# Two-layer decoder: retention, block attention, gated branches, feed-forward, prompt and decode

A Trainium2 kernel in raw Bass, and a series of changes to it. Each change is traced through the code, then its result is given.

Five engines run separate programs over `DEPTH` layers, ordered only by semaphores. SP loads weight units into two `RAW` slots; ACT and DVE split each unit into `WH` and `WL`, marked by `hi_ready` and `lo_ready`, and PE multiplies the high and low parts of weights and activations into PSUM. Each projection result is a tile: its last matmul increments `tile_done`, and the engine that empties its bank increments `tile_free`, whose seed lets PE run two tiles ahead. Between the projection phases come prompt attention, paged decode attention through `PG` and `KTT`, and retention, with buffers such as `QK`, `PR`, `PT` and `KTT` laid over the same SBUF bytes. Thresholds are cumulative, offset per layer by constants such as `lay * NT`.

## The inputs

The reference program's inputs, by name, type and shape:

~~~text
x_prompt: float32 [1, 512, 1024]
x_sample: float32 [8, 4, 1024]
cache_k: float32 [2, 80, 128, 8, 64]
cache_v: float32 [2, 80, 128, 8, 64]
state_ret: float32 [2, 8, 4, 128, 256]
page_table: int32 [8, 8]
g_mix: float32 [2, 1024]
w_in: float32 [2, 1024, 6656]
w_br_ret: float32 [2, 1024, 1024]
w_br_att: float32 [2, 512, 1024]
w_out: float32 [2, 1024, 1024]
g_ffn: float32 [2, 1024]
w_gu: float32 [2, 1024, 5632]
w_down: float32 [2, 2816, 1024]
g_final: float32 [1024]
~~~

## The kernel

This version passes the check below. Parts that the changes do not touch are left out, as marked.

~~~python
from contextlib import ExitStack, contextmanager
import numpy as np
import concourse.bass as bass
from concourse import mybir
F32 = mybir.dt.float32
F32R = mybir.dt.float32r
I32 = mybir.dt.int32
ALU = mybir.AluOpType
ACT = mybir.ActivationFunctionType
AX = mybir.AxisListType.X
P = 128
D_MODEL, SEQ, DEPTH = 1024, 512, 2
DEC_B, DEC_L, PAST, PAGE = 8, 4, 1024, 128
R_HEADS, R_DK, R_DV = 4, 128, 256
M_HEADS, M_DH, M_BLOCK = 8, 64, 256
D_FF = 2816
EPS = 1e-6
NS = DEC_B * DEC_L
N = SEQ + NS
HALF = N // 2
KT = D_MODEL // P
FT = D_FF // P
TT = SEQ // P + 1
ROWS = [P] * (TT - 1) + [NS]
UC = 256
N_PAGES = PAST // PAGE
GRP = 4
NG = DEC_B // GRP
BIG = 1e30
M_SCALE = M_DH ** -0.5
LOG_G = np.log1p(-np.exp2(-5.0 - np.arange(R_HEADS, dtype=np.float32))).astype(np.float32)
G_CHUNK = [float(x) for x in np.exp(LOG_G * np.float32(P))]
G_STEP = [float(x) for x in np.exp(LOG_G * np.float32(DEC_L))]
PHASES = [("mqk", 4, 20), ("mv", 2, 10), ("rqk", 4, 20), ("rv", 4, 20), ("rg", 4, 8), ("br_ret", 8, 16),
          ("br_att", 8, 16), ("out", 4, 8), ("gu", 22, 44), ("down", 16, 8)]
U0, T0, _u, _t = {}, {}, 0, 0
for _n, _a, _b in PHASES:
    U0[_n], T0[_n] = _u, _t
    _u, _t = _u + _a, _t + _b
NU, NT = _u, _t
NX = 4 * KT + FT
X0 = {"rg": KT, "br_att": 2 * KT, "out": 3 * KT, "gu": 4 * KT, "down": 4 * KT + FT}
S0N = {"rg": 0, "br_ret": KT, "br_att": 2 * KT, "gu": 3 * KT}
V0N = {"rg": 0, "br_att": KT, "gu": 2 * KT}
NSIG, NVAL = 3 * KT + FT, 2 * KT + FT
C_MQ, C_MV, C_RQ, C_RV, C_RG, C_GR, C_GA = 3072, 4096, 0, 1024, 2048, 4608, 5632
CA_PARTS = [("causal", P), ("dect", 4 * P), ("qdt", 4 * P), ("cosr", TT * 64), ("sinr", TT * 64),
            ("cosm", TT * 32), ("sinm", TT * 32), ("kdec", 4), ("kdecs", 4), ("own", NG * NS), ("headm", 8),
            ("sel", 16), ("seqm", 8), ("qds", 128), ("decs", 128), ("rank", 4)]
CA, _c = {}, 0
for _n, _w in CA_PARTS:
    CA[_n] = (_c, _w)
    _c += _w
NCA = _c
def shape_constants():
    f = np.float32
    t = np.zeros((P, NCA), f)
    def put(name, a):
        a = np.asarray(a, f)
        t[:a.shape[0], CA[name][0]:CA[name][0] + CA[name][1]] = a.reshape(a.shape[0], -1)
# ... lines 61 to 93 left out
    def __init__(self, eng, sem):
        self.eng, self.sem, self.base, self.n = eng, sem, 0, 0
    def mark(self, ins):
        ins.then_inc(self.sem, 1)
        self.n += 1
    def wait(self):
        self.eng.wait_ge(self.sem, self.base + self.n)
    def hold(self):
        hold(self.eng, self.sem, self.base + self.n)
    @contextmanager
    def loop(self, count, each):
        base, n = self.base, self.n
        with self.eng.Fori(0, count) as i:
            self.base, self.n = base + n + i * each, 0
            yield i
            assert self.n == each, f"marks in the loop: {self.n}, not {each}"
        self.base, self.n = base, n + count * each
IDLE = []
def hold(eng, sem, value):
    if isinstance(value, int):
        return eng.wait_ge(sem, value)
    with eng.register() as count:
        eng.reg_mov(count, value)
        eng.wait_ge(IDLE[0], 0)
        eng.wait_ge(sem, count)
def build(nc, x_prompt, x_sample, cache_k, cache_v, state_ret, page_table, g_mix, w_in, w_br_ret, w_br_att,
# ... lines 120 to 123 left out
    def at(name, shape, dt=F32, off=None):
        size = 4 * int(np.prod(shape[1:]))
        if off is None:
            off, top[0] = top[0], top[0] + (size + 31) // 32 * 32
        assert off + size <= 229344, (name, off + size)
        return nc.alloc_sbuf_tensor_at(name, shape, dt, offset=off)
    def sem(name):
        return ctx.enter_context(nc.semaphore(name))
    XT = at("XT", [P, KT, N])
    XH, XL = at("XH", [P, KT, N], F32R), at("XL", [P, KT, N], F32R)
    RAW = at("RAW", [P, 2, 8 * UC])
    WH, WL = at("WH", [P, 2, 8 * UC], F32R), at("WL", [P, 2, 8 * UC], F32R)
    FIX = at("FIX", [P, 2 * P])
    IDENT, ONES = FIX[:, 0:P], FIX[:, P:2 * P]
    GT = at("GT", [P, 40])
    RSTDB = at("RSTDB", [P, N])
    EA = at("EA", [P, 2, N])
    EB = at("EB", [P, 2, N])
    SM = at("SM", [P, 96])
    RT, RTK, VAR = SM[:, 0:5], SM[:, 5:10], SM[:, 10:15]
    MX, NM, RSUM, RINV = SM[:, 16:18], SM[:, 18:20], SM[:, 20:22], SM[:, 22:24]
    SSQ, RMS, RRS = SM[:, 24:28], SM[:, 28:32], SM[:, 32:36]
    BS, BM, PEN, BIAS, EQ = SM[:, 40:44], SM[:, 44:49], SM[:, 50:54], SM[:, 54:59], SM[:, 60:64]
    T1A, ES, SRI, MHALF = SM[:, 64:66], SM[:, 68:73], SM[:, 74:75], SM[:, 80:85]
    PTAB = at("PTAB", [1, DEC_B * N_PAGES], I32)
    XS = EA[:, 0, 0:512].rearrange("p (a c) -> p a c", a=2)
    RO1, RO2 = EA[:, 1, 0:256], EA[:, 1, 256:512]
    IND, QD = EA[:, 0, 0:512], EA[:, 1, 0:512]
    DIAG = EA[:].rearrange("p a n -> p (a n)")[:, 0:TT * P].rearrange("p (t c) -> p t c", t=TT)
    R0 = top[0]
    AH, AL = at("AH", [P, FT, N], F32R, R0), at("AL", [P, FT, N], F32R, R0 + FT * N * 4)
    CL = at("CL", [P, NCA], F32, R0)
    R1 = R0 + NCA * 4 + 32 & ~31
    MOH, MOL = at("MOH", [P, 4, N], F32R, R1), at("MOL", [P, 4, N], F32R, R1 + 16 * N)
    GREG = R1 + 32 * N
    G1 = at("G1", [P, KT, N], F32, GREG)
    ROREG = GREG + 4 * KT * N
    ROH, ROL = at("ROH", [P, KT, N], F32R, ROREG), at("ROL", [P, KT, N], F32R, ROREG + 4 * KT * N)
    o = GREG
    MT = at("MT", [P, 8, N], F32, o); o += 32 * N
    MV = at("MV", [P, TT, 512], F32, o); o += TT * 2048
    PG = at("PG", [P, 2, GRP, 512], F32, o); o += GRP * 4096
    QK = at("QK", [P, TT, 1024], F32, o)
    PR = at("PR", [P, 2, 512], F32, o)
    PT = at("PT", [P, 2, 4, 512], F32, o + 4096)
    KTT = at("KTT", [P, GRP, 4, P], F32, o); o += GRP * 2048
    SP_ = at("SP_", [P, PAST + NS], F32, o); o += 4 * (PAST + NS)
    PTS = at("PTS", [P, 9, P], F32, o); o += 9 * 512
    QB = at("QB", [P, 4, 256], F32, o); o += 4096
    OS = at("OS", [P, 512], F32, o)
    RQ = at("RQ", [P, TT, 512], F32, GREG)
    ROT = G1
    o = ROREG
    RTT = at("RTT", [P, 8, N], F32, o); o += 32 * N
    RK = at("RK", [P, TT, 512], F32, o)
    QM = at("QM", [P, 4, 256], F32, o)
    KM = at("KM", [P, 2, 512], F32, o + 4096); o += TT * 2048
    RV = at("RV", [P, TT, 1024], F32, o)
    S0 = at("S0", [P, 2, 4, 256], F32, o)
    SN = at("SN", [P, 2, 4, 256], F32, o + 8192); o += TT * 4096
    ST = at("ST", [P, 4, 256], F32, o)
    XIN = at("XIN", [P, TT, D_MODEL], F32, GREG)
    GIN = at("GIN", [40, P], F32, GREG + TT * 4096)
    YO = at("YO", [P, 2, D_MODEL], F32, GREG)
    PS = ctx.enter_context(nc.psum_tensor("PS", [P, 8, 512], F32))
    def cl(name, rows=P):
        a, w = CA[name]
        return CL[0:rows, a:a + w]
# ... lines 192 to 205 left out
    page_in = [sem("page_in0"), sem("page_in1")]
    qb_ready, kt_done, kt_act, kt_dve, sc_done = (sem(s) for s in ("qb_ready", "kt_done", "kt_act", "kt_dve", "sc_done"))
    sel_ready, e_done, pts_done, pts_act, pts_dve = (sem(s) for s in ("sel_ready", "e_done", "pts_done", "pts_act", "pts_dve"))
    pvs_page, os_ready, mos_done, mos_hi, mos_lo = (sem(s) for s in ("pvs_page", "os_ready", "mos_done", "mos_hi", "mos_lo"))
# ... lines 210 to 219 left out
    def diag(t, row):
        a = t[:, 0, 0:4]
        return bass.AP(a.tensor, a.offset + 0, [list(a.ap[0]), [256, 4], [36, 8], [1, 4]])
    @block.sync
    def _(sp):
# ... lines 225 to 230 left out
        with sp.Fori(0, DEPTH) as lay:
            def unit(u, slot, parts):
                sp.wait_ge(lo_ready, lay * NU + u + 1)
                for dst, src in parts:
                    sp.dma_start(dst, src).then_inc(landed[slot], 16)
            def rows(w, k0, k):
                return w[bass.ds(lay, 1), k0 * P:(k0 + k) * P, :].rearrange("o (k p) c -> p (o k) c", p=P)
            def full(u, slot, w, k, col):
                dst = RAW[:, slot, 0:k * UC].rearrange("p (k c) -> p k c", c=UC)
                h = k // 2
                unit(u, slot, [(dst[:, 0:h], rows(w, 0, h)[:, :, bass.ds(col, UC)]),
                               (dst[:, h:k], rows(w, h, h)[:, :, bass.ds(col, UC)])])
            def run(name, w, col, count, skip=0):
                with sp.Fori(0, count) as i:
                    for j in range(2):
                        full(U0[name] + skip + 2 * i + j, j, w, KT, col + (2 * i + j) * UC)
            run("mqk", w_in, C_MQ, 2)
            run("mv", w_in, C_MV, 1)
            run("rqk", w_in, C_RQ, 2)
            run("rv", w_in, C_RV, 2)
            run("rg", w_in, C_RG, 2)
            with sp.Fori(0, 4) as i:
                full(U0["br_ret"] + 2 * i, 0, w_in, KT, C_GR + i * UC)
                full(U0["br_ret"] + 2 * i + 1, 1, w_br_ret, KT, i * UC)
            with sp.Fori(0, 4) as i:
                full(U0["br_att"] + 2 * i, 0, w_in, KT, C_GA + i * UC)
                full(U0["br_att"] + 2 * i + 1, 1, w_br_att, 4, i * UC)
            run("out", w_out, 0, 2)
            with sp.Fori(0, FT // 2) as i:
                for j in range(2):
                    dst = RAW[:, j, :].rearrange("p (k c) -> p k c", c=UC)
                    src = rows(w_gu, 0, KT)
                    col = (2 * i + j) * P
                    unit(U0["gu"] + 2 * i + j, j, [(dst[:, :, 0:P], src[:, :, bass.ds(col, P)]),
                                                   (dst[:, :, P:UC], src[:, :, bass.ds(col + D_FF, P)])])
            with sp.Fori(0, KT) as m:
                for j in range(2):
                    dst = RAW[:, j, 0:11 * P].rearrange("p (k c) -> p k c", c=P)
                    src = rows(w_down, 11 * j, 11)[:, :, bass.ds(m * P, P)]
                    unit(U0["down"] + 2 * m + j, j, [(dst[:, 0:6], src[:, 0:6]), (dst[:, 6:11], src[:, 6:11])])
        for t in range(TT):
            sp.wait_ge(o_scaled, DEPTH * 5 + t + 1)
            n = ROWS[t]
            dst = y_prompt[0, t * P:(t + 1) * P, :] if t < TT - 1 else y_sample.rearrange("b l d -> (b l) d")
            sp.dma_start(dst, YO[0:n, t % 2, :]).then_inc(y_out, 16)
            if t < TT - 2:
                sp.wait_ge(y_out, 16 * (t + 1))
        sp.wait_ge(y_out, 16 * TT)
    @block.gpsimd
    def _(pool):
        pool.dma_start(PTAB[:], page_table.rearrange("b n -> (b n)").unsqueeze(0)).then_inc(ptab_in, 16)
        pool.memset(MHALF, -0.5).then_inc(mhalf_set, 1)
        pool.wait_ge(mhalf_set, 1)
        pool.memset(SM[:, 87:88], 0.0).then_inc(tile_free, 2)
        pool.memset(SM[:, 88:89], 0.0).then_inc(rot_free, 2)
        hold(pool, ptab_in, 16)
        def norm(count):
            hold(pool, nvar, count)
            pool.tensor_tensor(RT, VAR, MHALF, ALU.pow).then_inc(nrt, 1)
        norm(1)
        with pool.Fori(0, DEPTH) as lay:
            hold(pool, tile_done, lay * NT)
            pool.dma_start(CL[:], consts_layer).then_inc(cl_in, 16)
            def page_quad(r):
                g, kv, p = r // 16, r % 16 // 8, r % 8
                if r >= 2:
                    q = r - 2
                    qg, qkv, qp = q // 16, q % 16 // 8, q % 8
                    if qkv == 0:
                        hold(pool, kt_done, lay * 64 + 4 * (qg * 8 + qp + 1))
                    else:
                        hold(pool, pvs_page, lay * 16 + qg * 8 + qp + 1)
                for b in range(GRP):
                    e = (g * GRP + b) * N_PAGES + p
                    page = pool.value_load(PTAB[0:1, e:e + 1], min_val=0, max_val=cache_k.shape[1] - 1)
                    src = (cache_k, cache_v)[kv][bass.ds(lay, 1), bass.ds(page, 1)]
                    pool.dma_start(PG[:, r % 2, b, :], src.rearrange("o n p h d -> p (o n h d)"))\
                        .then_inc(page_in[r % 2], 16)
            page_quad(0)
            page_quad(1)
# ... lines 311 to 313 left out
            pool.dma_start(k_sample[bass.ds(lay, 1)].rearrange("o b l h d -> (o b l) (h d)"),
                           QK[0:NS, TT - 1, 512:1024]).then_inc(kv_out, 16)
            hold(pool, tile_free, lay * NT + T0["rqk"] + 2)
            pool.dma_start(v_prompt[bass.ds(lay, 1)].rearrange("o b (t p) h d -> p (o b t) (h d)", p=P),
                           MV[:, 0:TT - 1, :]).then_inc(kv_out, 16)
# ... lines 319 to 349 left out
    def _(pe):
        def norm(count):
            pe.wait_ge(sq_added, 8 * count)
            for t, n in enumerate(ROWS):
                last = pe.matmul(PS[0:n, 4, t:t + 1], EB[:, 1, t * P:t * P + n], ONES[:, 0:1], start=True, stop=True)
            last.then_inc(nsum, 1)
            pe.wait_ge(ndiag, count)
            for t in range(TT - 1):
                pe.matmul(PS[:, 5, t * P:(t + 1) * P], ONES, DIAG[:, t, :], start=True, stop=True)
            pe.matmul(PS[:, 6, 0:NS], ONES[0:NS, :], DIAG[0:NS, TT - 1, 0:NS], start=True, stop=True).then_inc(nbc, 1)
# ... lines 360 to 372 left out
        with pe.Fori(0, DEPTH) as lay:
            def split_ready(u):
                pe.wait_ge(lo_ready, lay * NU + u + 1 + 2)
            def token_tiles(u, slot, n0):
                split_ready(u)
                wh = WH[:, slot, :].rearrange("p (k c) -> p k c", c=UC)
                wl = WL[:, slot, :].rearrange("p (k c) -> p k c", c=UC)
                for t, n in enumerate(ROWS):
                    tile = n0 + t
                    bank = 2 * ((slot * TT + t) % 2)
                    pe.wait_ge(tile_free, lay * NT + tile + 1)
                    for k in range(KT):
                        a, b = XH[:, k, t * P:t * P + n], XL[:, k, t * P:t * P + n]
                        pe.matmul(PS[0:n, bank, 0:UC], a, wh[:, k], start=k == 0, stop=False)
                        pe.matmul(PS[0:n, bank, 0:UC], a, wl[:, k], start=False, stop=False)
                        last = pe.matmul(PS[0:n, bank, 0:UC], b, wh[:, k], start=False, stop=k == KT - 1)
                    last.then_inc(tile_done, 1)
            def feature_tile(tile, pair, slot, cols, c0, kts, rhs, first=True, final=True):
                wh = WH[:, slot, 0:len(kts) * cols].rearrange("p (k c) -> p k c", c=cols)
                wl = WL[:, slot, 0:len(kts) * cols].rearrange("p (k c) -> p k c", c=cols)
                hi, lo = rhs
                if first:
                    pe.wait_ge(tile_free, lay * NT + tile + 1)
                for i, k in enumerate(kts):
                    for a, w, x in ((0, wh, hi), (1, wh, lo), (2, wl, hi)):
# ... lines 398 to 402 left out
                if final:
                    last.then_inc(tile_done, 1)
                return last
            def unit2(u, slot, tile, kts, rhs):
                split_ready(u)
                feature_tile(tile, 0, slot, UC, 0, kts, rhs)
                feature_tile(tile + 1, 1, slot, UC, P, kts, rhs)
            def transposes(srcs, base):
                for j, src in enumerate(srcs):
                    if j >= 2:
                        done = tr_act if j % 2 == 0 else tr_dve
                        pe.wait_ge(done, lay * 8 + base // 2 + j // 2)
                    for t, n in enumerate(ROWS):
                        bank = 4 + 2 * (j % 2) + (t == TT - 1)
                        dst = PS[:, bank, t * P:(t + 1) * P] if t < TT - 1 else PS[:, bank, 0:NS]
                        last = pe.transpose(dst, src[0:n, t], IDENT[0:n, 0:n])
                    last.then_inc(tr_done, 1)
                pe.wait_ge(tr_act, lay * 8 + base // 2 + 4)
                pe.wait_ge(tr_dve, lay * 8 + base // 2 + 4)
            with pe.Fori(0, 3) as i:
                for j in range(2):
                    token_tiles(2 * i + j, j, (2 * i + j) * TT)
            pe.wait_ge(rot_free, lay * 40 + 22)
            transposes([QK[:, :, j * P:(j + 1) * P] for j in range(8)], 0)
            pe.wait_ge(tile_free, lay * NT + T0["rqk"] + 2)
            def scores(n):
                h, t = divmod(n, 4)
                r = slice(64 * (h % 2), 64 * (h % 2) + 64)
                if n >= 2:
                    pe.wait_ge(s_exp, lay * 32 + n - 1)
                pe.matmul(PS[:, 4 + n % 2, 0:(t + 1) * P], MT[r, h // 2, t * P:(t + 1) * P],
                          MT[r, 4 + h // 2, 0:(t + 1) * P], start=True, stop=True).then_inc(s_done, 1)
            scores(0)
            for n in range(32):
                h, t = divmod(n, 4)
                if n + 1 < 32:
                    scores(n + 1)
                pe.wait_ge(s_prob, lay * 32 + n + 1)
                if n >= 2:
                    pe.wait_ge(pt_evac, lay * 32 + n - 1)
# ... lines 443 to 459 left out
            for g in range(NG):
                if g:
                    pe.wait_ge(mos_lo, lay * 2 + g)
                for p in range(N_PAGES):
# ... lines 464 to 475 left out
                    for hp in range(4):
                        for b in range(GRP):
                            last = pe.matmul(PS[32 * b:32 * b + 32, 4 + p // 4, (p % 4) * P:(p % 4 + 1) * P],
                                             QB[:, hp, (g * GRP + b) * 32:(g * GRP + b + 1) * 32],
                                             KTT[:, b, hp, :], start=hp == 0, stop=hp == 3)
                    last.then_inc(sc_done, 1)
                for hp in range(4):
                    for b in range(GRP):
                        last = pe.matmul(PS[32 * b:32 * b + 32, 6, 0:NS],
                                         QB[:, hp, (g * GRP + b) * 32:(g * GRP + b + 1) * 32],
                                         MT[:, 4 + hp, SEQ:N], start=hp == 0, stop=hp == 3)
                last.then_inc(sc_done, 1)
                pe.wait_ge(e_done, lay * 2 + g + 1)
                for p in range(N_PAGES):
# ... lines 490 to 514 left out
            transposes([RQ[:, :, j * P:(j + 1) * P] for j in range(4)]
                       + [RK[:, :, j * P:(j + 1) * P] for j in range(4)], 8)
            pe.wait_ge(tile_free, lay * NT + T0["rg"] + 2)
            def inner(c):
                if c:
                    pe.wait_ge(in_masked, lay * 5 + c)
                for h in range(R_HEADS):
                    last = pe.matmul(PS[:, 4, h * P:(h + 1) * P], RTT[:, 4 + h, c * P:(c + 1) * P],
                                     RTT[:, h, c * P:(c + 1) * P], start=True, stop=True)
                last.then_inc(in_done, 1)
# ... lines 525 to 542 left out
            def turn(c):
                pe.wait_ge(o_scaled, lay * 5 + c + 1)
                if c:
                    pe.wait_ge(ot_act, lay * 5 + c)
                    pe.wait_ge(ot_dve, lay * 5 + c)
                for j in range(8):
                    last = pe.transpose(PS[:, j // 4, (j % 4) * P:(j % 4 + 1) * P], RV[:, c, j * P:(j + 1) * P], IDENT)
                last.then_inc(ot_done, 1)
# ... lines 551 to 594 left out
            with pe.Fori(0, 2) as i:
                for j in range(2):
                    unit2(U0["rg"] + 2 * i + j, j, T0["rg"] + 4 * i + 2 * j, kk, x)
            for name, rhs, ks in (("br_ret", (ROH, ROL), kk), ("br_att", (MOH, MOL), kk[:4])):
                hold(pe, x_lo, lay * NX + 16)
                with pe.Fori(0, 4) as i:
                    unit2(U0[name] + 2 * i, 0, T0[name] + 4 * i, kk, x)
                    unit2(U0[name] + 2 * i + 1, 1, T0[name] + 4 * i + 2, ks, rhs)
            hold(pe, x_lo, lay * NX + 24)
            with pe.Fori(0, 2) as i:
                for j in range(2):
                    unit2(U0["out"] + 2 * i + j, j, T0["out"] + 4 * i + 2 * j, kk, (ROH, ROL))
            norm(2 * lay + 2)
            with pe.Fori(0, FT // 2) as i:
                for j in range(2):
                    unit2(U0["gu"] + 2 * i + j, j, T0["gu"] + 4 * i + 2 * j, kk, x)
            hold(pe, x_lo, lay * NX + 54)
            with pe.Fori(0, KT // 2) as i:
                for m in range(2):
                    for j in range(2):
                        u, tile = U0["down"] + 4 * i + 2 * m + j, T0["down"] + 2 * i + m
                        split_ready(u)
                        last = feature_tile(tile, m, j, P, 0, range(11 * j, 11 * j + 11), (AH, AL), j == 0, j == 1)
# ... lines 618 to 629 left out
    def _(act):
        def x_parts(m, gcol, ready, squared):
            hold(act, *ready)
            act.activation(XH[:, m, :], XT[:, m, :], ACT.Copy, scale=GT[:, gcol])
            hold(act, sq_added, squared)
            act.activation(EB[:, 0, :], XT[:, m, :], ACT.Square).then_inc(hi_val, 1)
# ... lines 636 to 638 left out
        with act.Fori(0, DEPTH) as lay:
            def split(u, slot, n, prev):
                act.wait_ge(landed[slot], (lay * NU // 2 + u // 2 + 1) * 32 if isinstance(u, int)
                            else lay * (NU * 16) + u * 16 + (32 - 16 * slot))
                act.wait_ge(*prev)
                act.activation(WH[:, slot, 0:n], RAW[:, slot, 0:n], ACT.Copy).then_inc(hi_ready, 1)
            def ahead(name, i, j, per, n=8 * UC):
                split(2 * i + (U0[name] + j + 1), (j + 1) % 2, n,
                      (tile_done, lay * NT + T0[name] + per * j + i * (2 * per)))
            def done(tile):
                act.wait_ge(tile_done, lay * NT + tile + 1)
            def rotated_tiles(name, i, j, scale, r0):
                for t, n in enumerate(ROWS):
                    tile = i * (2 * TT) + (T0[name] + j * TT + t)
                    bank = (j * TT + t) % 2
                    done(tile)
                    act.wait_ge(rot_free, lay * 40 + i * (2 * TT) + (r0 + j * TT + t + 1))
                    act.activation(XS[0:n, bank, :], PS[0:n, 2 * bank, 0:UC], ACT.Copy,
                                   scale=scale[0:n, t:t + 1]).then_inc(tile_free, 1)
            def value_tiles(name, i, j, dst):
                for t, n in enumerate(ROWS):
                    hold(act, tile_done, lay * NT + i * (2 * TT) + (T0[name] + j * TT + t + 1))
                    act.activation(dst[0:n, t, bass.ds(i * (2 * UC) + j * UC, UC)], PS[0:n, 2 * ((j * TT + t) % 2), 0:UC],
                                   ACT.Copy, scale=RT[0:n, t:t + 1]).then_inc(tile_free, 1)
            def copy_transposes(dst, base):
                for j in range(0, 8, 2):
                    act.wait_ge(tr_done, lay * 16 + base + j + 1)
                    act.activation(dst[:, j, 0:SEQ], PS[:, 4, :], ACT.Copy)
                    act.activation(dst[:, j, SEQ:N], PS[:, 5, 0:NS], ACT.Copy).then_inc(tr_act, 1)
            split(0, 0, 8 * UC, (tile_done, lay * NT))
            act.wait_ge(ndiag, 2 * lay + 1)
            with act.Fori(0, 2) as i:
                for j in range(2):
                    ahead("mqk", i, j, TT)
                    rotated_tiles("mqk", i, j, RT, 0)
            for j in range(2):
                ahead("mv", 0, j, TT)
                value_tiles("mv", 0, j, MV)
            copy_transposes(MT, 0)
            def exp(n):
                w = (n % 4 + 1) * P
                act.wait_ge(s_max, lay * 32 + n + 1)
                if n >= 2:
                    act.wait_ge(pt_done, lay * 32 + n - 1)
                act.activation(PR[:, n % 2, 0:w], PS[:, 4 + n % 2, 0:w], ACT.Exp, bias=NM[:, n % 2:n % 2 + 1],
                               scale=M_SCALE, accum_out=RSUM[:, n % 2:n % 2 + 1]).then_inc(s_exp, 1)
            act.wait_ge(kv_out, lay * 64 + 64)
            exp(0)
            for n in range(32):
                h, t = divmod(n, 4)
                if n + 1 < 32:
                    exp(n + 1)
                act.wait_ge(pt_done, lay * 32 + n + 1)
                act.activation(PT[:, h % 2, 0:t + 1, t * P:(t + 1) * P],
                               PS[:, 6 * (1 - n % 2), 0:(t + 1) * P].rearrange("p (k c) -> p k c", c=P),
                               ACT.Copy).then_inc(pt_evac, 1)
                if t == 3 and h % 2:
                    hp = h // 2
                    act.wait_ge(pv_done, lay * 4 + hp + 1)
                    act.activation(MOH[:, hp, 0:SEQ], PS[:, 1 + 6 * (hp % 2), :], ACT.Copy).then_inc(mo_hi, 1)
            for g in range(NG):
                for p in range(N_PAGES):
                    q = g * 8 + p
                    for b in (0, 2):
                        act.wait_ge(kt_done, lay * 64 + 4 * q + b + 1)
                        act.wait_ge(sc_done, lay * 18 + 9 * g + p)
                        act.activation(KTT[:, b, :, :], PS[:, b, :].rearrange("p (k c) -> p k c", c=P),
                                       ACT.Copy).then_inc(kt_act, 1)
                act.wait_ge(sel_ready, lay * 2 + g + 1)
                for k in range(4):
                    act.activation(SP_[:, k * 256:(k + 1) * 256], PS[:, 4 + k // 2, (k % 2) * 256:(k % 2 + 1) * 256],
                                   ACT.Exp, bias=BIAS[:, k:k + 1], scale=M_SCALE, accum_out=ES[:, k:k + 1])
                act.activation(SP_[:, PAST:PAST + NS], PS[:, 6, 0:NS], ACT.Exp, bias=BIAS[:, 4:5], scale=M_SCALE,
                               accum_out=ES[:, 4:5]).then_inc(e_done, 1)
                act.wait_ge(pts_done, lay * 4 + 2 * g + 1)
                act.activation(PTS[:, 0:4, :], PS[:, 0, :].rearrange("p (k c) -> p k c", c=P), ACT.Copy)\
                    .then_inc(pts_act, 1)
                act.wait_ge(mos_done, lay * 2 + g + 1)
                act.activation(MOH[:, :, SEQ + 16 * g:SEQ + 16 * (g + 1)],
                               PS[:, 3, 0:64].rearrange("p (k c) -> p k c", c=16), ACT.Copy).then_inc(mos_hi, 1)
            for j in range(2):
                ahead("rqk", 0, j, TT)
                rotated_tiles("rqk", 0, j, RT, 20)
            for j in range(2):
# ... lines 723 to 740 left out
            def out_turned(c):
                act.wait_ge(ot_done, lay * 5 + c + 1)
                act.activation(ROT[:, 0:4, c * P:(c + 1) * P], PS[:, 0, :].rearrange("p (k c) -> p k c", c=P),
                               ACT.Copy).then_inc(ot_act, 1)
# ... lines 745 to 754 left out
            def sig(tile, dst, src, e):
                act.wait_ge(tile_free, lay * NT + tile + 3)
                act.activation(EB[:, dst, :], EA[:, src, :], ACT.Sigmoid).then_inc(sig_done, 1)
            act.wait_ge(st_out, lay * 16 + 16)
            for b in range(2):
                act.wait_ge(sn_out[b], lay * 64 + 64)
            with act.Fori(0, 2) as i:
                for j in range(2):
                    ahead("rg", i, j, 2)
                    for m in range(2):
                        k = 4 * i + (2 * j + m)
                        sig(k + T0["rg"], m, m, k)
                        hold(act, val_ready, lay * NVAL + k + (V0N["rg"] + 1))
                        act.activation(ROH[:, bass.ds(k, 1), :], EA[:, m:m + 1, :], ACT.Copy).then_inc(hi_val, 1)
            with act.Fori(0, 4) as i:
                for j in range(2):
                    ahead("br_ret", i, j, 2)
                    if j == 0:
                        for m in range(2):
                            sig(4 * i + (T0["br_ret"] + m), m, m, 0)
            with act.Fori(0, 4) as i:
                for j in range(2):
                    ahead("br_att", i, j, 2, 4 * UC if j == 0 else 8 * UC)
                    for m in range(2):
                        if j == 0:
                            sig(4 * i + (T0["br_att"] + m), m, m, 0)
                        else:
                            hold(act, val_ready, lay * NVAL + 2 * i + (V0N["br_att"] + m + 1))
# ... lines 783 to 797 left out
            def down(i, m, last=False):
                k = 2 * i + m
                split(4 * i + (U0["down"] + 2 * m + 1), 1, 11 * P, (tile_done, lay * NT + k + T0["down"]))
                if not last:
                    split(4 * i + (U0["down"] + 2 * m + 2), 0, 8 * UC, (half_done, lay * KT + k + 1))
                x_parts(bass.ds(k, 1), bass.ds(24 * lay + k + 8, 1),
                        (tile_free, lay * NT + k + (T0["down"] + 3)), (2 * lay + 2) * KT + k)
# ... lines 805 to 819 left out
    def _(dve):
        own = Order(dve, dve_own)
        pair = [PS[:, 2 * p:2 * p + 2, 0:HALF] for p in range(2)]
        def halves(a):
            return a.rearrange("p (h c) -> p h c", h=2)
        RB = halves(RSTDB[:])
        def norm(count):
            dve.wait_ge(nsum, count)
            dve.tensor_scalar(VAR[:, 0:TT - 1], PS[:, 4, 0:TT - 1], 1.0 / D_MODEL, EPS, ALU.mult, ALU.add)
            dve.tensor_scalar(VAR[0:NS, TT - 1:TT], PS[0:NS, 4, TT - 1:TT], 1.0 / D_MODEL, EPS,
                              ALU.mult, ALU.add).then_inc(nvar, 1)
            dve.wait_ge(nrt, count)
            dve.tensor_scalar(RTK, RT, R_DK ** -0.5, None, ALU.mult)
            dve.tensor_tensor(DIAG, IDENT.unsqueeze(1).to_broadcast([P, TT, P]),
                              RT.unsqueeze(2).to_broadcast([P, TT, P]), ALU.mult).then_inc(ndiag, 1)
            dve.wait_ge(nbc, count)
            dve.tensor_copy(RSTDB[:, 0:SEQ], PS[:, 5, :])
            own.mark(dve.tensor_copy(RSTDB[:, SEQ:N], PS[:, 6, 0:NS]))
        def low_x(m, gcol, hi, squared):
            dve.wait_ge(hi_val, hi)
            dve.scalar_tensor_tensor(out=XL[:, m, :], in0=XT[:, m, :], scalar=GT[:, gcol],
                                     in1=XH[:, m, :].bitcast(F32), op0=ALU.mult, op1=ALU.subtract).then_inc(x_lo, 1)
            dve.wait_ge(sq_added, squared)
            dve.tensor_tensor(EB[:, 1, :], EB[:, 1, :], EB[:, 0, :], ALU.add).then_inc(sq_added, 1)
# ... lines 844 to 849 left out
        def input_tile(m):
            dve.wait_ge(xt_done, m + 2)
            dve.tensor_copy(XT[:, m, 0:SEQ], PS[:, 4 + 2 * (m % 2), :])
            dve.tensor_copy(XT[:, m, SEQ:N], PS[:, 5 + 2 * (m % 2), 0:NS]).then_inc(xt_copied, 1)
# ... lines 854 to 858 left out
        norm(1)
        dve.memset(SM[:, 90:91], 0.0).then_inc(lo_ready, 2)
        with dve.Fori(0, DEPTH) as lay:
            own.base, own.n, start = lay * LAYER_MARKS + own.n, 0, own.n
            def split(u, slot, n):
                dve.wait_ge(hi_ready, lay * NU + u + 1)
                dve.tensor_tensor(WL[:, slot, 0:n], RAW[:, slot, 0:n], WH[:, slot, 0:n].bitcast(F32),
                                  ALU.subtract).then_inc(lo_ready, 1)
            def ahead(name, i, j, n=8 * UC):
                split(2 * i + (U0[name] + j + 1), (j + 1) % 2, n)
# ... lines 869 to 883 left out
            def rope_pairs(a):
                v = a.rearrange("p (h z w) -> p h z w", z=2, w=32)
                return v[:, :, 0, :], v[:, :, 1, :]
            def retnet_pairs(a):
                v = a.rearrange("p (h w z) -> p h w z", z=2, w=64)
                return v[:, :, :, 0], v[:, :, :, 1]
            def rotated_tiles(name, i, j, dst, col, tables, heads, pairs, r0):
                for t, n in enumerate(ROWS):
                    tile = i * (2 * TT) + (T0[name] + j * TT + t)
                    dve.wait_ge(tile_free, lay * NT + tile + 3)
                    w = tables[0].shape[-1] // TT
                    rotate(XS[0:n, (j * TT + t) % 2, :], dst[0:n, t, bass.ds(col, UC)],
                           tables[0][0:n, t * w:(t + 1) * w], tables[1][0:n, t * w:(t + 1) * w], n, heads, pairs,
                           lay * 40 + i * (2 * TT) + (r0 + j * TT + t + 2))
            def copy_transposes(dst, base):
                for j in range(1, 8, 2):
                    dve.wait_ge(tr_done, lay * 16 + base + j + 1)
                    dve.tensor_copy(dst[:, j, 0:SEQ], PS[:, 6, :])
                    dve.tensor_copy(dst[:, j, SEQ:N], PS[:, 7, 0:NS]).then_inc(tr_dve, 1)
            split(0, 0, 8 * UC)
            hold(dve, cl_in, lay * 16 + 16)
            with own.loop(2, 2 * TT) as i:
                for j in range(2):
                    ahead("mqk", i, j)
                    rotated_tiles("mqk", i, j, QK, i * (2 * UC) + j * UC, (cl("cosm"), cl("sinm")), 4, rope_pairs, 0)
            for j in range(2):
                ahead("mv", 0, j)
# ... lines 911 to 934 left out
                                      ALU.subtract).then_inc(mo_lo, 1)
            dve.wait_ge(kv_out, lay * 64 + 64)
            dve.wait_ge(tr_act, lay * 8 + 4)
            dve.wait_ge(mo_lo, lay * 4 + 4)
            own.mark(dve.memset(QB[:], 0.0))
            own.wait()
            for hp in range(4):
                for z in range(2):
                    r = slice(64 * z, 64 * z + 64)
                    last = dve.tensor_copy(
                        QB[r, hp, :].rearrange("p (b c) -> p b c", c=32)[:, :, 8 * hp + 4 * z:8 * hp + 4 * z + 4],
                        MT[r, hp, SEQ:N].rearrange("p (b q) -> p b q", q=DEC_L))
            last.then_inc(qb_ready, 1)
            for g in range(NG):
                for p in range(N_PAGES):
                    q = g * 8 + p
                    for b in (1, 3):
                        dve.wait_ge(kt_done, lay * 64 + 4 * q + b + 1)
                        dve.wait_ge(sc_done, lay * 18 + 9 * g + p)
                        dve.tensor_copy(KTT[:, b, :, :], PS[:, b, :].rearrange("p (k c) -> p k c", c=P))\
                            .then_inc(kt_dve, 1)
                dve.wait_ge(sc_done, lay * 18 + 9 * g + 9)
                blocks = PS[:, 4:6, :].rearrange("p a (k c) -> p (a k) c", c=M_BLOCK)
                dve.tensor_tensor(PS[:, 6, 0:NS], PS[:, 6, 0:NS], cl("own")[:, g * NS:(g + 1) * NS], ALU.add)
                dve.tensor_reduce(BS, blocks, AX, ALU.add)
                own.mark(dve.tensor_reduce(BM[:, 0:4], blocks, AX, ALU.max))
                own.wait()
                dve.tensor_reduce(BM[:, 4:5], PS[:, 6, 0:NS], AX, ALU.max)
                own.mark(dve.tensor_reduce(T1A[:, 0:1], BS, AX, ALU.min))
                own.wait()
                own.mark(dve.scalar_tensor_tensor(out=EQ, in0=BS, scalar=T1A[:, 0:1], in1=cl("rank"),
                                                  op0=ALU.is_equal, op1=ALU.mult))
                own.wait()
                own.mark(dve.tensor_reduce(T1A[:, 1:2], EQ, AX, ALU.max))
                own.wait()
                own.mark(dve.tensor_scalar(PEN, EQ, T1A[:, 1:2], -BIG, ALU.is_equal, ALU.mult))
                own.wait()
# ... lines 972 to 1010 left out
            def masked(c):
                dve.wait_ge(in_done, lay * 5 + c + 1)
                if c:
                    dve.wait_ge(o_done, lay * 4 + c)
                    dve.tensor_tensor(QD.rearrange("p (h c) -> p h c", c=P), RTT[:, 0:4, c * P:(c + 1) * P],
                                      cl("qdt").rearrange("p (h c) -> p h c", c=P), ALU.mult)
                dve.tensor_tensor(IND, PS[:, 4, :], cl("dect"), ALU.mult).then_inc(in_masked, 1)
            def variances(c, k):
                dve.wait_ge(ssq_ready, lay * 5 + c + 1)
                dve.tensor_scalar(RMS[:, 0:k], SSQ[:, 0:k], 1.0 / R_DV, EPS, ALU.mult, ALU.add).then_inc(var_ready, 1)
            def out_turned(c):
                dve.wait_ge(ot_done, lay * 5 + c + 1)
                dve.tensor_copy(ROT[:, 4:8, c * P:(c + 1) * P], PS[:, 1, :].rearrange("p (k c) -> p k c", c=P))\
                    .then_inc(ot_dve, 1)
# ... lines 1025 to 1048 left out
            def key_of(b):
                if b >= 2:
                    dve.wait_ge(ss_done, lay * 8 + b - 1)
                dve.tensor_scalar(KM[0:NS, b % 2, :], RK[0:NS, TT - 1, :], cl("seqm", NS)[:, b:b + 1], None,
                                  ALU.mult).then_inc(km_ready, 1)
# ... lines 1054 to 1069 left out
            def done(tile):
                dve.wait_ge(tile_done, lay * NT + tile + 1)
            def scaled(tile, p, dst):
                done(tile)
                dve.tensor_tensor(halves(dst), pair[p], RB, ALU.mult).then_inc(tile_free, 1)
            hold(dve, ot_act, lay * 5 + 5)
            dve.wait_ge(ot_dve, lay * 5 + 5)
# ... lines 1077 to 1093 left out
            with own.loop(4, 0) as i:
                for j in range(2):
                    ahead("br_ret", i, j)
                    for m in range(2):
# ... lines 1098 to 1100 left out
                        else:
                            dve.wait_ge(sig_done, lay * NSIG + 2 * i + (S0N["br_ret"] + m + 1))
                            done(tile)
                            dve.tensor_tensor(G1[:, bass.ds(2 * i + m, 1), :].rearrange("p o (h c) -> p (o h) c", h=2),
                                              pair[m], halves(EB[:, m, :]), ALU.mult).then_inc(tile_free, 1)
            with own.loop(4, 0) as i:
                for j in range(2):
                    ahead("br_att", i, j, 4 * UC if j == 0 else 8 * UC)
                    for m in range(2):
# ... lines 1110 to 1112 left out
                        else:
                            dve.wait_ge(sig_done, lay * NSIG + 2 * i + (S0N["br_att"] + m + 1))
                            done(tile)
                            dve.tensor_tensor(halves(EA[:, m, :]), pair[m], halves(EB[:, m, :]), ALU.mult)\
                                .then_inc(tile_free, 1)
                            dve.wait_ge(tile_free, lay * NT + tile + 3)
                            k = bass.ds(2 * i + m, 1)
                            dve.tensor_tensor(G1[:, k, :], G1[:, k, :], EA[:, m:m + 1, :], ALU.add).then_inc(val_ready, 1)
# ... lines 1121 to 1123 left out
            def residual(tile, p, k, gcol, hi, squared):
                done(tile)
                x = XT[:, bass.ds(k, 1), :]
                v = x.rearrange("p o (h c) -> p (o h) c", h=2)
                dve.tensor_tensor(v, v, pair[p], ALU.add).then_inc(tile_free, 1)
                dve.wait_ge(tile_free, lay * NT + tile + 3)
                low_x(bass.ds(k, 1), bass.ds(gcol, 1), hi, squared)
            own.mark(dve.memset(EB[:, 1, :], 0.0))
# ... lines 1132 to 1141 left out
            with own.loop(FT // 2, 2) as i:
                for j in range(2):
# ... lines 1144 to 1150 left out
                    own.wait()
                    dve.wait_ge(tile_free, lay * NT + tile + 4)
                    dve.tensor_tensor(EA[:, 1, :], EA[:, 1, :], EB[:, 0, :], ALU.mult).then_inc(val_ready, 1)
                    dve.wait_ge(hi_val, lay * NX + f + (X0["gu"] + 1))
                    dve.tensor_tensor(AL[:, bass.ds(f, 1), :], EA[:, 1:2, :], AH[:, bass.ds(f, 1), :].bitcast(F32),
                                      ALU.subtract).then_inc(x_lo, 1)
            def down(i, m, last=False):
                k = 2 * i + m
                split(4 * i + (U0["down"] + 2 * m + 1), 1, 11 * P)
                if not last:
                    split(4 * i + (U0["down"] + 2 * m + 2), 0, 8 * UC)
                residual(k + T0["down"], m, k, 24 * lay + k + 8, lay * NX + k + (X0["down"] + 1),
                         (2 * lay + 2) * KT + k)
# ... lines 1164 to 1176 left out
LAYER_MARKS = 192
def kernel(**inputs):
# ... lines 1179 to 1186 left out
    args = [nc.dram_tensor(f"in_{n}", a.shape, mybir.dt.from_np(a.dtype), kind="ExternalInput").ap()
# ... lines 1188 to 1191 left out
    args += [nc.dram_tensor(f"out_{i}", s, F32, kind="ExternalOutput").ap() for i, s in enumerate(outs)]
# ... lines 1193 to 1196 left out
~~~

## The check

Each version is built for the chip and then run in the instruction-level simulator with its race detector on. The run must end, and the outputs must be finite and agree with the reference within bounds. A version can fail by a data race (a PSUM bank conflict among them), a semaphore race, a deadlock, NaN or inf, wrong values, a read of memory that it has not written, or a refusal by the build. The simulator fills memory that was never written with NaN and refuses most reads of bytes that still belong to an earlier tile.

## Change 1, to the kernel above

~~~diff
--- before.py
+++ after.py
@@ -33,11 +33,11 @@
 G_STEP = [float(x) for x in np.exp(LOG_G * np.float32(DEC_L))]
 PHASES = [("mqk", 4, 20), ("mv", 2, 10), ("rqk", 4, 20), ("rv", 4, 20), ("rg", 4, 8), ("br_ret", 8, 16),
           ("br_att", 8, 16), ("out", 4, 8), ("gu", 22, 44), ("down", 16, 8)]
-U0, T0, _u, _t = {}, {}, 0, 0
+U0, T0, _u, _t = {}, {}, 0, 1
 for _n, _a, _b in PHASES:
     U0[_n], T0[_n] = _u, _t
     _u, _t = _u + _a, _t + _b
-NU, NT = _u, _t
+NU, NT = _u, _t - 1
 NX = 4 * KT + FT
 X0 = {"rg": KT, "br_att": 2 * KT, "out": 3 * KT, "gu": 4 * KT, "down": 4 * KT + FT}
 S0N = {"rg": 0, "br_ret": KT, "br_att": 2 * KT, "gu": 3 * KT}
@@ -281,7 +281,8 @@
         pool.dma_start(PTAB[:], page_table.rearrange("b n -> (b n)").unsqueeze(0)).then_inc(ptab_in, 16)
         pool.memset(MHALF, -0.5).then_inc(mhalf_set, 1)
         pool.wait_ge(mhalf_set, 1)
-        pool.memset(SM[:, 87:88], 0.0).then_inc(tile_free, 2)
+        pool.memset(SM[:, 89:90], 0.0).then_inc(tile_done, 1)
+        pool.memset(SM[:, 87:88], 0.0).then_inc(tile_free, 3)
         pool.memset(SM[:, 88:89], 0.0).then_inc(rot_free, 2)
         hold(pool, ptab_in, 16)
         def norm(count):
@@ -289,7 +290,7 @@
             pool.tensor_tensor(RT, VAR, MHALF, ALU.pow).then_inc(nrt, 1)
         norm(1)
         with pool.Fori(0, DEPTH) as lay:
-            hold(pool, tile_done, lay * NT)
+            hold(pool, tile_done, lay * NT + 1)
             pool.dma_start(CL[:], consts_layer).then_inc(cl_in, 16)
             def page_quad(r):
                 g, kv, p = r // 16, r % 16 // 8, r % 8
@@ -421,7 +422,7 @@
                 pe.wait_ge(tr_dve, lay * 8 + base // 2 + 4)
             with pe.Fori(0, 3) as i:
                 for j in range(2):
-                    token_tiles(2 * i + j, j, (2 * i + j) * TT)
+                    token_tiles(2 * i + j, j, T0["mqk"] + (2 * i + j) * TT)
             pe.wait_ge(rot_free, lay * 40 + 22)
             transposes([QK[:, :, j * P:(j + 1) * P] for j in range(8)], 0)
             pe.wait_ge(tile_free, lay * NT + T0["rqk"] + 2)
@@ -665,7 +666,7 @@
                     act.wait_ge(tr_done, lay * 16 + base + j + 1)
                     act.activation(dst[:, j, 0:SEQ], PS[:, 4, :], ACT.Copy)
                     act.activation(dst[:, j, SEQ:N], PS[:, 5, 0:NS], ACT.Copy).then_inc(tr_act, 1)
-            split(0, 0, 8 * UC, (tile_done, lay * NT))
+            split(0, 0, 8 * UC, (tile_done, lay * NT + 1))
             act.wait_ge(ndiag, 2 * lay + 1)
             with act.Fori(0, 2) as i:
                 for j in range(2):
@@ -950,7 +951,8 @@
                     q = g * 8 + p
                     for b in (1, 3):
                         dve.wait_ge(kt_done, lay * 64 + 4 * q + b + 1)
-                        dve.wait_ge(sc_done, lay * 18 + 9 * g + p)
+                        if q:
+                            dve.wait_ge(sc_done, lay * 18 + 9 * g + p)
                         dve.tensor_copy(KTT[:, b, :, :], PS[:, b, :].rearrange("p (k c) -> p k c", c=P))\
                             .then_inc(kt_dve, 1)
                 dve.wait_ge(sc_done, lay * 18 + 9 * g + 9)
~~~

The change numbers tiles from one, seeds `tile_done` with 1 and `tile_free` with 3, adjusts `NT` and the literal waits, and drops DVE's `sc_done` wait at `q == 0`. Two things are to be checked: whether every `tile_done` and `tile_free` threshold still names the tile it named before, and whether earlier readers of the bytes under `KTT[:, 1]` and `KTT[:, 3]` finish before DVE's first copies.

`PHASES` lists 20+10+20+20+8+16+16+8+44+8 = 170 tiles, so `_t` ends at 171 and `NT = _t - 1` is 170. With one seeded count, `lay * NT + tile + 1` needs `lay * 170 + tile` marks, and the tile numbered `tile` from one makes that mark. With three seeded, PE's `tile_free` wait needs `tile - 2` releases in the layer, leaving two tiles in flight. `token_tiles` starts at `T0["mqk"]`; Pool and ACT's first `split` ask for the seed plus all earlier layers. Every printed threshold keeps its tile.

At `q == 0` the dropped threshold is `lay * 18`. DVE passed that count in the previous layer, at `9 * g + 9` with `g` one.

`KTT[:, 1]` and `KTT[:, 3]` lie over `PR[:, 1]`, `PT[:, 0, 1]` and parts of `QK`. DVE has waited for `kv_out` at `lay * 64 + 64`. PE enters its page loop after transposing `QK` and after 32 steps gated by `s_prob` and `pt_evac`. The Trainium skill ("TensorE: Matmul & The Clock Gate") has matmuls complete in program order, so `kt_done` implies those reads ended.

Verdict: it passes the check.

Result: the version passed the check.

## Change 2, on top of change 1

~~~diff
--- before.py
+++ after.py
@@ -702,7 +702,8 @@
                     q = g * 8 + p
                     for b in (0, 2):
                         act.wait_ge(kt_done, lay * 64 + 4 * q + b + 1)
-                        act.wait_ge(sc_done, lay * 18 + 9 * g + p)
+                        if q:
+                            act.wait_ge(sc_done, lay * 18 + 9 * g + p)
                         act.activation(KTT[:, b, :, :], PS[:, b, :].rearrange("p (k c) -> p k c", c=P),
                                        ACT.Copy).then_inc(kt_act, 1)
                 act.wait_ge(sel_ready, lay * 2 + g + 1)
~~~

The change makes ACT skip its `sc_done` wait before the `KTT[:, 0]` and `KTT[:, 2]` copies when `q` is zero. Two things are to be checked: whether `kt_done` at `q == 0` implies that the previous layer's score matmuls have read `KTT`, and whether all accesses to the `QK`, `PR` and `PT` bytes under those slices end before the first copies.

At `q == 0` the skipped threshold is `lay * 18`: zero in the first layer, the earlier layer's two groups of nine marks in the second. `kt_done` counts four per page step, 64 per layer, so `lay * 64 + b + 1` names a page of the current layer, behind the whole previous layer on PE. ACT's own `split(0, 0, 8 * UC, ...)` has also waited for `lay * 170 + 1`, the seed and every earlier tile, including `down` tiles issued after the score loop. By the in-order completion of matmuls that the Trainium skill's TensorE page states, the old score matmuls have read `KTT`.

`KTT[:, 0]` lies over `PR[:, 0]` and `QK[:, 0, 0:512]`; `KTT[:, 2]` over `PT[:, 0, 0]` and `QK[:, 1, 0:512]`. Those `QK` columns feed transposes 0 to 3, and ACT has waited for `tr_done` at `lay * 16 + 7`, and for `kv_out`. At `n` = 31 it waits for `pt_done` at `lay * 32 + 32` and, with `hp` = 3, `pv_done` at `lay * 4 + 4`. PE transposes `PR` only after `s_prob`. All accesses have ended.

Verdict: it passes the check.

Result: the version passed the check.

## Change 3, on top of change 2

~~~diff
--- before.py
+++ after.py
@@ -33,7 +33,7 @@
 G_STEP = [float(x) for x in np.exp(LOG_G * np.float32(DEC_L))]
 PHASES = [("mqk", 4, 20), ("mv", 2, 10), ("rqk", 4, 20), ("rv", 4, 20), ("rg", 4, 8), ("br_ret", 8, 16),
           ("br_att", 8, 16), ("out", 4, 8), ("gu", 22, 44), ("down", 16, 8)]
-U0, T0, _u, _t = {}, {}, 0, 1
+U0, T0, _u, _t = {}, {}, 0, 0
 for _n, _a, _b in PHASES:
     U0[_n], T0[_n] = _u, _t
     _u, _t = _u + _a, _t + _b
~~~

The change starts the `T0` offsets at zero again and keeps `NT = _t - 1`, the seeds of `tile_done` and `tile_free`, and the literal `+ 1` waits. Two things are to be checked: whether `done(tile)` is met only after that tile's last matmul has incremented `tile_done`, and whether `NT` equals the number of tiles that PE marks in a layer.

Pool's memset raises `tile_done` to 1, and `T0["mqk"]` is now 0. In layer 0 ACT's `done(0)` asks for 0 + 0 + 1 = 1, which the seed meets with no tile marked. The `split` waits before it ask for 1 and 0, and `rot_free` is seeded, so none of ACT's waits up to the activation that reads `PS[0:n, 0, 0:UC]` names a matmul of tile 0. PE needs `lo_ready` at 3 before it begins that tile.

Tile 1 is no better. `done(1)` asks for 2, reached by the seed and tile 0's last matmul. Matmuls complete in program order, so at that mark tile 1 has completed nothing, and bank 2 has held no result; the printed work ahead of the layers uses banks 4 to 7. No wait keeps ACT from reading PSUM that has not been written.

`tile_free` seeded with 3 also lets PE run three tiles ahead over two banks, and `NT` is 170 - 1 = 169 against 170 marks. The first adds overwriting of a bank still in use; the second first matters in layer 1, after the early reads.

Verdict: it reads memory that it has not written, or goes out of bounds.

Result: the version read memory that it had not written, or went out of bounds.

~~~text
RuntimeError: Attempt to read data for psum tensor PS (id: 1) accessed memory that's partially uninitialized
~~~
